# Two adaLN-conditioned layers: spatial-gating MLP, pooling mixer, then RMSNorm

A Trainium2 kernel in Tile, and a series of changes to it. Each change is traced through the code, then its result is given.

The kernel runs two conditioned layers over 2048 tokens and a final RMSNorm, with activations, intermediate products and fused weights passed through DRAM tiles. The matmuls of `v_phase` and `unit` are seven-product Strassen forms; in these and in the plain matmuls of `fuse` and the output projections, each operand is a high and a low float32r part multiplied by `mm3` on TensorE into PSUM banks of one tag. `Stream` loads weights on the sync queue, mostly into `raw` tiles, a few jobs ahead and splits them into nine `pair` slots; `side` is a queue of small norm, modulation and load steps that `do_side` pops between matmul groups. Tile derives the semaphores from the order in which the code traces reads and writes, and hands each tag's slots on in the order of first writes. The correctness of a pacing change therefore rests on which side step has been traced by the time a matmul reads its result, and on which tiles hold a tag's slots.

## The inputs

The reference program's inputs, by name, type and shape:

~~~text
x: float32 [1, 2048, 1024]
c: float32 [1, 1024]
ctx: float32 [1, 256, 1024]
c_ctx: float32 [1024]
ada_w: float32 [2, 1024, 3072]
ada_b: float32 [2, 3072]
norm_g: float32 [2, 1024]
final_g: float32 [1024]
gmlp_w_in: float32 [1, 1024, 6144]
gmlp_vnorm_g: float32 [1, 2048]
gmlp_vnorm_b: float32 [1, 2048]
gmlp_w_s: float32 [1, 8, 128, 128]
gmlp_b_s: float32 [1, 8, 128]
gmlp_w_out: float32 [1, 2048, 1024]
pool_w_in: float32 [1, 1024, 4096]
pool_w_grp: float32 [1, 4, 512, 512]
pool_scale: float32 [1, 2048]
pool_w_out: float32 [1, 2048, 1024]
attn_w_in: float32 [0, 1024, 2560]
attn_sink: float32 [0, 16]
attn_w_out: float32 [0, 1024, 1024]
~~~

## The kernel

This version passes the check below.

~~~python
from collections import deque
from contextlib import ExitStack
from functools import partial
import numpy as np
import concourse.bass as bass
import concourse.tile as tile
from concourse import mybir
from concourse.masks import make_identity
from concourse._compat import with_exitstack
F32 = mybir.dt.float32
F32R = mybir.dt.float32r
AF = mybir.ActivationFunctionType
ALU = mybir.AluOpType
P = 128
D = 1024
L = 2048
KD = D // P
NC = 16
TB = 512
W2 = 2 * TB
WIN = (2, 4, 8, 16)
EPS = 1e-6
SMALL = (("c", KD), ("ada_b0", 24), ("ada_b1", 24), ("norm_g0", KD), ("norm_g1", KD),
         ("vn_g", NC), ("vn_b", NC), ("pool_scale", NC), ("final_g", KD))
NPAIR = 9
LAST = ((W2 - 8, 388), (W2 + 380, 388), (W2 + 768, 256))
class Stream:
    LEAD = 4
    def __init__(self):
        self.jobs, self.ready, self.loaded, self.made, self.ahead = [], {}, 0, 0, 3
    def add(self, *jobs):
        self.jobs.extend(jobs)
        return list(range(len(self.jobs) - len(jobs), len(self.jobs)))
    def make(self, n=1):
        for _ in range(n):
            while self.loaded < min(len(self.jobs), self.made + 1 + self.LEAD):
                load = self.jobs[self.loaded][0]
                if load is not None:
                    load()
                self.loaded += 1
            if self.made < len(self.jobs):
                self.ready[self.made] = self.jobs[self.made][1]()
                self.made += 1
    def get(self, i):
        self.make(max(0, i + self.ahead + 1 - self.made))
        return self.ready[i]
@with_exitstack
def hybrid_kernel(ctx: ExitStack, tc: tile.TileContext, a: dict):
    nc = tc.nc
    cst = ctx.enter_context(tc.tile_pool(name="cst", bufs=1))
    big = ctx.enter_context(tc.tile_pool(name="big", bufs=1))
    pair_pool = ctx.enter_context(tc.tile_pool(name="pair", bufs=NPAIR))
    sp = ctx.enter_context(tc.tile_pool(name="sp", bufs=2))
    ps = ctx.enter_context(tc.tile_pool(name="ps", bufs=8, space=bass.MemoryType.PSUM))
    dram = ctx.enter_context(tc.tile_pool(name="dram", bufs=1, space=bass.MemoryType.DRAM))
    wf_d = dram.tile([8, 2, P, 2, 4, P], F32, name="wf_d")
    t_d = dram.tile([2, 8, 2, P, W2], F32, name="t_d")
    x1_d = dram.tile([KD, P, L], F32, name="x1_d")
    x2_d = dram.tile([KD, P, W2], F32, name="x2_d")
    v_d = dram.tile([2, 8, P, 8, 2 * P], F32, name="v_d")
    y_d = dram.tile([NC, P, L], F32, name="y_d")
    mx_d = dram.tile([NC, P, L], F32, name="mx_d")
    gs_d = dram.tile([NC, P, L], F32, name="gs_d")
    bt_d = dram.tile([8, P, 2 * P], F32, name="bt_d")
    BIG = {"A": 6, "V": 4, "Q": 2, "X": 2}
    def bigtile(tag, dtype=F32R, name="big"):
        return big.tile([P, W2 * 2], dtype, name=name, tag=tag, bufs=BIG[tag])
    wk = None
    WK = {}
    def work(tag, width=512):
        return wk.tile([P, WK[tag][0]], F32, name=tag, tag=tag, bufs=WK[tag][1])[:, 0:width]
    def bank(name="ps"):
        return ps.tile([P, 512], F32, name=name, tag="ps")
    def part(pair, *idx):
        return tuple(t[idx] for t in pair)
    every = slice(None)
    def mm3(out, w, x, first, last, onto=False):
        nc.tensor.matmul(out, w[0], x[0], start=first and not onto, stop=False, skip_group_check=onto)
        nc.tensor.matmul(out, w[0], x[1], start=False, stop=False, skip_group_check=onto)
        nc.tensor.matmul(out, w[1], x[0], start=False, stop=last, skip_group_check=onto)
    def put(pair, src):
        nc.scalar.copy(pair[0], src)
        nc.vector.tensor_sub(pair[1], src, pair[0].bitcast(F32))
    side = deque()
    def do_side(n=1000):
        for _ in range(min(n, len(side))):
            side.popleft()()
    st = Stream()
    def st_load(dst, src):
        st.last = nc.sync.dma_start(dst, src).ins
    def load(dst, src):
        with tc.issue_after(st.last):
            nc.sync.dma_start(dst, src)
    def new_pair():
        return (pair_pool.tile([P, 512], F32R, name="whi", tag="whi"),
                pair_pool.tile([P, 512], F32R, name="wlo", tag="wlo"))
    RAW = {}
    def raw_tile():
        return RAW["pool"].tile([P, W2], F32, name="raw", tag="raw")
    def split(src):
        p = new_pair()
        put(p, src)
        return p
    def half_jobs(src, step=W2):
        box = []
        def load():
            box.append(raw_tile())
            for o in range(0, W2, step):
                st_load(box[0][:, o:o + step], src()[:, o:o + step])
        return (load, lambda: split(box[0][:, 0:512])), (None, lambda: split(box[0][:, 512:W2]))
    def halves(src, step=W2):
        return st.add(*half_jobs(src, step))
    ORDER = (1, 2, 4, 6, 7, 5, 3)
    def unit_jobs(q):
        m = {}
        def load():
            r1, r2 = r = [raw_tile(), raw_tile()]
            for kh in range(2):
                st_load(r[kh], q(kh))
            m["b"] = r1[:, 0:512], r1[:, 512:W2], r2[:, 0:512], r2[:, 512:W2]
        def j1():
            return split(m["b"][0])
        def j2():
            return split(m["b"][2])
        def j4():
            b11, b12, b21, b22 = m["b"]
            nc.vector.tensor_sub(b11, b12, b11)
            m["t2"] = work("t2")
            nc.vector.tensor_sub(m["t2"], b22, b11)
            nc.vector.tensor_sub(b21, b21, m["t2"])
            return split(b21)
        def j7():
            b11, b12, b21, b22 = m["b"]
            nc.vector.tensor_sub(b12, b22, b12)
            return split(b12)
        return [(load, j1), (None, j2), (None, j4), (None, lambda: split(m["t2"])), (None, j7),
                (None, lambda: split(m["b"][0])), (None, lambda: split(m["b"][3]))]
    def unit_jobs_made(m, c, q):
        src = ((q, 0, 0), (q, 1, 0), (t_d, 1, 0), (t_d, 1, 1), (t_d, 0, 1), (t_d, 0, 0), (q, 1, 1))
        jobs, box = [], []
        for i, (t, kh, nh) in enumerate(src):
            o = (i % 2) * 512
            def load(i=i, o=o, t=t, kh=kh, nh=nh):
                if i % 2 == 0:
                    box.append(raw_tile())
                src = t_d[m, c, kh] if t is t_d else q(kh)
                st_load(box[-1][:, o:o + 512], src[:, nh * 512:nh * 512 + 512])
            jobs.append((load, lambda i=i, o=o: split(box[i // 2][:, o:o + 512])))
        return jobs
    def two_units(u, g, mixed):
        n = 3 if mixed else len(ORDER)
        i = st.add(*u[:n], *g[:n], *u[n:], *g[n:])
        m = len(ORDER) + n
        return dict(zip(ORDER, i[:n] + i[2 * n:m])), dict(zip(ORDER, i[n:2 * n] + i[m:]))
    def wf(c, kh):
        return wf_d[c, kh].rearrange("p h k n -> p (h k n)")
    def half_job(src):
        box = []
        def load():
            box.append(raw_tile()[:, 0:512])
            st_load(box[0], src())
        return st.add((load, lambda: split(box[0])))[0]
    def fusion_jobs(g):
        rhs, lhs = [], [[], []]
        for kh in range(2):
            for cc in range(4):
                if kh == 0 and cc % 2 == 0:
                    rhs += halves(lambda cc=cc: a["pool_grp"][g, cc // 2], 512 if g == 0 and cc == 0 else W2)
                lhs[kh].append(half_job(lambda kh=kh, cc=cc: a["pool_wpT"][g, cc, :, kh * 512:kh * 512 + 512]))
        return rhs, lhs
    VORDER = (1, 2, 6, 7, 5, 3, 4)
    def v_jobs():
        out = []
        for n in range(2):
            row, low, last = [None] * 4, [None] * 4, [None] * 4
            both = []
            def first(k, n=n, row=row):
                def load():
                    r = raw_tile()
                    st_load(r, a["g_wv"][n, k])
                    row[k] = r[:, 0:512], r[:, 512:W2]
                return load, lambda: split(row[k][0])
            def second(k, n=n, low=low, both=both):
                def load():
                    if k % 2 == 0:
                        both.append(raw_tile())
                    low[k] = both[-1][:, (k % 2) * 512:(k % 2) * 512 + 512]
                    st_load(low[k], a["g_wv"][n, k + 4, :, 0:512])
                return load, lambda: split(low[k])
            def sixth(k, n=n, row=row, low=low, last=last):
                def load():
                    last[k] = work("s")
                    st_load(last[k], a["g_wv"][n, k + 4, :, 512:W2])
                def make():
                    b11, b12 = row[k]
                    nc.vector.tensor_sub(b11, b12, b11)
                    t2 = work("t2")
                    nc.vector.tensor_sub(t2, last[k], b11)
                    nc.vector.tensor_sub(low[k], low[k], t2)
                    return split(t2)
                return load, make
            def seventh(k, row=row, last=last):
                def make():
                    b12 = row[k][1]
                    nc.vector.tensor_sub(b12, last[k], b12)
                    return split(b12)
                return None, make
            made = {1: first, 2: second, 6: sixth, 7: seventh,
                    5: lambda k, row=row: (None, lambda: split(row[k][0])),
                    3: lambda k, last=last: (None, lambda: split(last[k])),
                    4: lambda k, low=low: (None, lambda: split(low[k]))}
            out.append({pn: st.add(*[made[pn](k) for k in range(4)]) for pn in VORDER})
        return out
    def ug_jobs():
        return [two_units(unit_jobs(lambda kh, c=c: a["g_wu"][c, kh]), unit_jobs(lambda kh, c=c: a["g_wg"][c, kh]), False)
                for c in range(8)]
    def y0_job(c, b):
        box = []
        def load():
            box.append(work("s"))
            st_load(box[0], y_d[c, :, b * TB:(b + 1) * TB])
        return load, lambda: split(box[0])
    def c_jobs(y, w):
        jobs = []
        for c in range(0, NC, 2):
            h = [half_jobs(lambda c=c: w[c]) for c in (c, c + 1)]
            i = st.add(y(c), h[0][0], y(c + 1), h[1][0], h[0][1], h[1][1])
            jobs.append(((i[0], i[2]), (i[1], i[3]), (i[4], i[5])))
        return jobs
    def c0_jobs(b):
        return c_jobs(lambda c: y0_job(c, b), a["g_wo"])
    def y1_job(c, t0, n, pair):
        box = []
        def load():
            for src in (mx_d, gs_d):
                box.append(work("g", n))
                st_load(box[-1], src[c, :, t0:t0 + n])
        def make():
            mx, gs = box
            nc.vector.scalar_tensor_tensor(mx, mx, psc[:, c:c + 1], gs, ALU.mult, ALU.mult)
            p = pair()
            put(p, mx)
            return p
        return load, make
    def c1_jobs(t0, n):
        return c_jobs(lambda c: y1_job(c, t0, n, lambda: part(new_pair(), every, slice(0, n))), a["p_wo"])
    def c2_jobs(t0, n):
        held = []
        def y(c):
            def pair():
                if c % 4 == 0:
                    tag = ("V", "V", "Q", "X")[c // 4]
                    held.append((bigtile(tag), bigtile(tag)))
                return part(held[c // 4], every, slice((c % 4) * 512, (c % 4) * 512 + n))
            return st.add(y1_job(c, t0, n, pair))
        def w(c, h):
            return [half_job(lambda: a["p_wo"][c][:, h * 512:h * 512 + 512])]
        ys, ws = [], [[], []]
        for c in range(NC):
            ys += y(c)
            ws[0] += w(c, 0)
        for c in range(NC):
            ws[1] += w(c, 1)
        return ys, ws
    jf = [fusion_jobs(g) for g in range(4)]
    jv, jug, jc0 = [], [], []
    for b in (0, 2):
        jv.append(v_jobs())
        jug.append(ug_jobs())
        jc0 += [c0_jobs(b), c0_jobs(b + 1)]
    def pg_jobs():
        return [two_units(unit_jobs_made(0, c, partial(wf, c)),
                          unit_jobs_made(1, c, lambda kh, c=c: a["p_wg"][c, kh]), False) for c in range(8)]
    FIRST = ((0, 508), (508, 508))
    jpg = [pg_jobs()]
    jc1 = [c1_jobs(*s) for s in FIRST]
    jpg.append(pg_jobs())
    jc2 = [c2_jobs(*s) for s in LAST]
    l0_stack = ExitStack()
    RAW["pool"] = l0_stack.enter_context(tc.tile_pool(name="raw0", bufs=6))
    wk = l0_stack.enter_context(tc.tile_pool(name="wk0", bufs=1))
    WK.update(g=(512, 9), s=(512, 4), th=(512, 1), t2=(512, 2), ra=(512, 1), x=(512, 2), bw=(3 * P, 1))
    st.ahead = 4
    st.get(0)
    smalls = cst.tile([P, sum(w for _, w in SMALL)], F32, name="smalls")
    nc.gpsimd.dma_start(smalls, a["smalls"])
    small, o = {}, 0
    for name, w in SMALL:
        small[name] = smalls[:, o:o + w]
        o += w
    c_sb, vg, vb, psc, fg = (small[n] for n in ("c", "vn_g", "vn_b", "pool_scale", "final_g"))
    ada_b = [small[f"ada_b{i}"] for i in range(2)]
    norm_g = [small[f"norm_g{i}"] for i in range(2)]
    ident = cst.tile([P, P], F32, name="ident")
    make_identity(nc, ident)
    ones = cst.tile([P, P], F32, name="ones")
    nc.gpsimd.memset(ones, 1.0)
    nhalf = cst.tile([P, 8], F32, name="nhalf")
    nc.gpsimd.memset(nhalf, -0.5)
    for t in (vg, vb, psc):
        nc.gpsimd.tensor_scalar_mul(t, t, 0.5)
    warm = bank("warm")
    for i in range(10):
        nc.tensor.matmul(warm[:, 0:P], ones, ones, start=True, stop=True)
    th8 = cst.tile([P, KD], F32, name="th8")
    nc.scalar.activation(th8, c_sb, AF.Tanh, scale=0.5)
    cond = cst.tile([P, KD], F32, name="cond")
    nc.vector.scalar_tensor_tensor(cond, th8, 1.0, c_sb, ALU.add, ALU.mult)
    nc.vector.tensor_scalar_mul(cond, cond, 0.5)
    mod = [cst.tile([P, 24], F32, name=f"mod{i}") for i in range(2)]
    acol = [cst.tile([P, KD], F32, name=f"acol{i}") for i in range(2)]
    def ahead(n, fetch, places=2):
        got = []
        def get(i):
            while len(got) < min(n, i + 1 + places):
                got.append(fetch(len(got)))
            return got[i]
        return get
    def ada_steps(i, g0, ng, raw, acc_tile):
        box = []
        cols = slice(g0 * P, (g0 + ng) * P)
        def fetch(k):
            r = raw()[:, 0:ng * P]
            load(r, a["ada_w"][i, k, :, cols])
            return r
        row = ahead(KD, fetch, 1)
        def step(k):
            if k == 0:
                box.append(acc_tile())
            acc = box[0][:, 0:ng * P]
            r = row(k)
            if k == 0:
                nc.vector.tensor_scalar_mul(acc, r, cond[:, 0:1])
            else:
                nc.vector.scalar_tensor_tensor(acc, r, cond[:, k:k + 1], acc, ALU.mult, ALU.add)
        def last():
            acc = box[0]
            pm = bank("pm")
            for m in range(ng):
                nc.tensor.matmul(pm[:, m:m + 1], acc[:, m * P:(m + 1) * P], ones[:, 0:1], start=True, stop=True)
            s = slice(g0, g0 + ng)
            nc.vector.tensor_add(mod[i][:, s], pm[:, 0:ng], ada_b[i][:, s])
            if g0 < 16 <= g0 + ng:
                nc.vector.scalar_tensor_tensor(acol[i], mod[i][:, KD:2 * KD], 1.0, norm_g[i], ALU.add, ALU.mult)
        return [partial(row, 0)] + [partial(step, k) for k in range(KD)] + [last]
    def ada_late(i, *gs):
        return [f for g in gs for f in ada_steps(i, g, 4, lambda: work("x"), lambda: work("ra"))]
    def rsqrt(out, v, tmp):
        pw, cols = v.shape
        power = nc.gpsimd.tensor_tensor(out, v, nhalf[:pw, 0:cols], ALU.pow).ins
        nc.vector.tensor_mul(tmp, out, out)
        nc.vector.tensor_mul(tmp, tmp, v)
        nc.vector.tensor_scalar(tmp, tmp, -0.5, 1.5, ALU.mult, ALU.add)
        nc.vector.tensor_mul(out, out, tmp)
        return power
    class Rms:
        def __init__(self, n, acc, sq):
            self.n, self.acc_tag, self.sq_tag = n, acc, sq
        def square(self, x, first):
            n = self.n
            if first:
                self.acc = work(self.acc_tag, n)
                nc.scalar.activation(self.acc, x, AF.Square)
            else:
                sq = work(self.sq_tag, n)
                nc.scalar.activation(sq, x, AF.Square)
                nc.vector.tensor_add(self.acc, self.acc, sq)
        def root(self):
            n = self.n
            nt = (n + P - 1) // P
            pc = bank("pss")
            for t in range(nt):
                w = min(P, n - t * P)
                nc.tensor.matmul(pc[:w, t:t + 1], self.acc[:, t * P:t * P + w], ones[:, 0:1], start=True, stop=True)
            msq = sp.tile([P, 4], F32, name="msq")
            self.r = sp.tile([P, 4], F32, name="r0")
            tmp = sp.tile([P, 4], F32, name="r1")
            for lo_t, hi_t, w in ((0, n // P, P), (n // P, nt, n % P)):
                if hi_t > lo_t:
                    s = slice(lo_t, hi_t)
                    nc.vector.tensor_scalar(msq[:w, s], pc[:w, s], 1.0 / D, EPS, ALU.mult, ALU.add)
                    self.pow = rsqrt(self.r[:w, s], msq[:w, s], tmp[:w, s])
        def diagonals(self):
            n = self.n
            self.dg = []
            for o in range(0, n, P):
                w = min(P, n - o)
                dg = self.acc[:w, o:o + w]
                nc.vector.tensor_scalar_mul(dg, ident[:w, :w], self.r[:w, o // P:o // P + 1])
                self.dg.append(dg)
        def spread(self, keep=False):
            n = self.n
            pr = bank("pr")
            for t, dg in enumerate(self.dg):
                w = min(P, n - t * P)
                nc.tensor.matmul(pr[:, t * P:t * P + w], ones[:w, :], dg, start=True, stop=True)
            if keep:
                self.out = pr[:, 0:n]
                return
            self.out = sp.tile([P, 512], F32, name="rrow", tag="rrow", bufs=2)[:, 0:n]
            nc.scalar.copy(self.out, pr[:, 0:n])
        def steps(self, row):
            def step(d):
                self.square(row(d), d == 0)
            return [partial(step, d) for d in range(KD)] + [self.root, self.diagonals, self.spread]
    def src0(b):
        return lambda d: a["xT"][d, :, b * TB:(b + 1) * TB]
    def src1(b):
        return lambda d: x1_d[d, :, b * TB:(b + 1) * TB]
    def fetched_rms(src, n, acc, sq, wait=0):
        rms = Rms(n, acc, sq)
        def fetch(d):
            x = work(sq, n)
            load(x, src(d))
            return x
        row = ahead(KD, fetch, 1)
        def step(d):
            x = row(d)
            if d == 0:
                rms.square(x, True)
            else:
                nc.scalar.activation(x, x, AF.Square)
                nc.vector.tensor_add(rms.acc, rms.acc, x)
        pause = [lambda: None] * wait
        return rms, ([partial(row, 0)] + [partial(step, d) for d in range(KD)] + pause
                     + [rms.root] + pause + [rms.diagonals] + pause + [rms.spread])
    QN = {"A11": "A", "A12": "A", "A22": "A", "S1": "V", "S3": "V", "S2": "Q", "S4": "X"}
    class Rows:
        def __init__(self, i, src, rms):
            self.i, self.src, self.rms, self.q = i, src, rms, {}
        def quarter(self, name, k):
            if name not in self.q:
                tag = QN[name]
                self.q[name] = (bigtile(tag, name=name), bigtile(tag, name=name))
            return part(self.q[name], every, slice(k * 512, k * 512 + 512))
        def fetch(self, half, d, tile_of):
            x = tile_of()
            load(x, self.src[half](d))
            return x
        def modulate(self, half, d, x):
            i = self.i
            nc.vector.tensor_mul(x, x, self.rms[half].out)
            nc.scalar.activation(x, x, AF.Identity, bias=mod[i][:, d:d + 1], scale=acol[i][:, d:d + 1])
        def half_steps(self, half, rows=None):
            row = rows.__getitem__ if rows is not None else ahead(KD, lambda d: self.fetch(half, d, lambda: work("g")))
            def step(d):
                x = row(d)
                self.modulate(half, d, x)
                put(self.quarter(f"A{half + 1}{d // 4 + 1}", d % 4), x)
            return [partial(row, 0)] + [partial(step, d) for d in range(KD)]
        def sum_steps(self, tile_of):
            xs = {}
            def fetch(k):
                xs[k] = [self.fetch(h, kh * 4 + k, tile_of) for h in range(2) for kh in range(2)]
            def mods(k):
                if k < 3:
                    fetch(k + 1)
                for j, x in enumerate(xs[k]):
                    self.modulate(j // 2, (j % 2) * 4 + k, x)
            def one(k):
                h11, h12, h21, h22 = xs[k]
                for name, x in (("A11", h11), ("A12", h12), ("A22", h22)):
                    put(self.quarter(name, k), x)
                s = h22
                nc.vector.tensor_add(s, h21, h22)
                put(self.quarter("S1", k), s)
            def two(k):
                h11, h12, h21, s = xs[k]
                nc.vector.tensor_sub(s, s, h11)
                put(self.quarter("S2", k), s)
                nc.vector.tensor_sub(h21, h11, h21)
                put(self.quarter("S3", k), h21)
            def three(k):
                h11, h12, h21, s = xs[k]
                nc.vector.tensor_sub(h12, h12, s)
                put(self.quarter("S4", k), h12)
            return [partial(fetch, 0)] + [partial(f, k) for k in range(4) for f in (mods, one, two, three)]
        def rest_steps(self, rows):
            xs = {}
            def fetch(k):
                xs[k] = [self.fetch(1, kh * 4 + k, lambda: work("g")) for kh in range(2)]
            def one(k):
                if k < 3:
                    fetch(k + 1)
                for kh, x in enumerate(xs[k]):
                    self.modulate(1, kh * 4 + k, x)
                put(self.quarter("A22", k), xs[k][1])
            def two(k):
                h21, s = xs[k]
                nc.vector.tensor_add(s, h21, s)
                put(self.quarter("S1", k), s)
                nc.vector.tensor_sub(s, s, rows[k])
                put(self.quarter("S2", k), s)
            def three(k):
                h21 = xs[k][0]
                nc.vector.tensor_sub(h21, rows[k], h21)
                put(self.quarter("S3", k), h21)
            def four(k):
                t, u = work("g"), work("g")
                for x, name in ((t, "A12"), (u, "S2")):
                    hi, lo = self.quarter(name, k)
                    nc.vector.tensor_add(x, hi.bitcast(F32), lo.bitcast(F32))
                nc.vector.tensor_sub(t, t, u)
                put(self.quarter("S4", k), t)
            return ([partial(fetch, 0)] + [partial(f, k) for k in range(4) for f in (one, two, three)],
                    [partial(four, k) for k in range(4)])
        def operand(self, name):
            return [self.quarter(name, k) for k in range(4)]
    NAME = {1: "A11", 6: "S2", 2: "A12", 7: "S3", 4: "A22", 5: "S1", 3: "S4"}
    def unit(rows, idx, dest, done):
        o11, o12, o21, o22 = dest
        held = []
        def step(pn, pace=1):
            w = st.get(idx[pn])
            x = rows.operand(NAME[pn])
            b = bank("pu")
            for k in range(4):
                mm3(b, part(w, every, slice(k * P, (k + 1) * P)), x[k], k == 0, k == 3)
            if pn == 1:
                nc.scalar.copy(o12, b)
            elif pn == 2:
                nc.vector.tensor_add(o11, o12, b)
                done(0)
            elif pn == 4:
                held.append(b)
            elif pn == 6:
                nc.vector.tensor_add(o12, o12, b)
            elif pn == 7:
                nc.vector.tensor_add(o22, o12, b)
                nc.vector.tensor_add(o21, o22, held[0])
                done(2)
            elif pn == 5:
                nc.vector.tensor_add(o22, o22, b)
                nc.vector.tensor_add(o12, o12, b)
                done(3)
            else:
                nc.vector.tensor_add(o12, o12, b)
                done(1)
            do_side(pace)
        return step
    def fuse(g):
        for kh in range(2):
            pf = [bank("pf") for _ in range(4)]
            for cc in range(4):
                x = st.get(rhs_lhs(g)[0][cc])
                w = st.get(rhs_lhs(g)[1][kh][cc])
                for k in range(4):
                    mm3(pf[k], part(w, every, slice(k * P, (k + 1) * P)), x, cc == 0, cc == 3)
                do_side((1, 2, 2, 3)[g])
            for kk in range(4):
                t = work("t2")
                nc.scalar.copy(t, pf[kk])
                nc.scalar.dma_start(
                    wf_d[(g % 2) * 4:(g % 2) * 4 + 4, kh, :, g // 2, kk, :].rearrange("j p n -> p j n"),
                    t.rearrange("p (j n) -> p j n", j=4))
    def rhs_lhs(g):
        return jf[g]
    def sum_quarters(m, c, q):
        box = []
        def fetch():
            for kh in range(2):
                for o in (0, 512):
                    box.append(work("g"))
                    load(box[-1], q(kh)[:, o:o + 512])
        def sums():
            b11, b12, b21, b22 = box
            nc.vector.tensor_sub(b11, b12, b11)
            nc.vector.tensor_sub(b12, b22, b12)
            nc.vector.tensor_sub(b22, b22, b11)
            nc.vector.tensor_sub(b21, b21, b22)
            for j in range(4):
                nc.gpsimd.dma_start(t_d[m, c, j // 2, :, (j % 2) * 512:(j % 2) * 512 + 512], box[j])
        return [fetch, sums]
    def paired(jobs):
        f = [g for t in jobs for g in t]
        return f[:1] + [g for i in range(1, len(f) - 1, 2) for g in (f[i + 1], f[i])] + f[-1:]
    xbig, xb = [], []
    def row_start(d):
        if d == len(xb):
            if d % 4 == 0:
                xbig.append(bigtile("X", F32, "xb"))
            xb.append(xbig[-1][:, (d % 4) * 512:(d % 4) * 512 + 512])
            load(xb[d], src0(0)(d))
        return xb[d]
    def bias_steps():
        box = []
        def fetch():
            box.extend((bigtile("V", F32, "bt"), raw_tile(), raw_tile()))
            load(box[1], a["w_sT"])
            load(box[2], a["b_s"].broadcast_to([P, 8 * P]))
        def make():
            bt, wsT, bsb = box
            nc.gpsimd.tensor_scalar_mul(bsb, bsb, 0.5)
            for q in range(2):
                pw = bank("pw")
                nc.tensor.matmul(pw, ones, wsT[:, q * 512:q * 512 + 512], start=True, stop=True)
                for g in range(4 * q, 4 * q + 4):
                    for c in (2 * g, 2 * g + 1):
                        nc.vector.scalar_tensor_tensor(
                            bt[:, c * P:(c + 1) * P], pw[:, (g % 4) * P:(g % 4 + 1) * P], vb[:, c:c + 1],
                            bsb[:, g * P:(g + 1) * P], ALU.mult, ALU.add)
            nc.gpsimd.dma_start(bt_d.rearrange("g p n -> p g n"), bt.rearrange("p (g n) -> p g n", g=8))
        return [fetch, make]
    rms0 = [Rms(TB, "ra", "x")]
    ada = ada_steps(0, 0, 16, lambda: bigtile("V", F32, "araw"), lambda: bigtile("V", F32, "aacc"))
    rs = rms0[0].steps(row_start)
    rows = Rows(0, [src0(0), src0(1)], rms0)
    rest = lambda: None
    rms, steps = fetched_rms(src0(1), TB, "ra", "x", 2)
    rms0.append(rms)
    side.extend([ada[0], rs[0], rs[1], ada[1], rs[2], rest, ada[2], rs[3], rs[4], ada[3], rs[5], rest, ada[4], rs[6], rs[7], rest, ada[5],
                 rest, ada[6], rs[8], rest, ada[7], rs[9], rest, ada[8], rs[10], ada[9]])
    halfs = rows.half_steps(0, xb)
    two_ways = deque(steps)
    for f in halfs:
        side.append(f)
        for _ in range(2):
            if two_ways:
                side.append(two_ways.popleft())
    side.extend(two_ways)
    late = rows.rest_steps(xb)
    side.extend(bias_steps() + late[0])
    for g in range(4):
        fuse(g)
    while len(side) > len(late[0]):
        do_side(1)
    def v_phase(pb, rows):
        st.ahead = 0
        bst = sp.tile([P, 8, 4, 6], F32, name="bst", tag="bst", bufs=1)
        def finish(i, n, t, src):
            nc.scalar.activation(t, src, AF.Gelu_apprx_tanh)
            nc.vector.bn_stats(bst[:, i, n, :], t)
            nc.gpsimd.dma_start(v_d[pb, 2 * n:2 * n + 2, :, i, :].rearrange("c p n -> p c n"),
                                t.rearrange("p (c n) -> p c n", c=2))
        for n in range(2):
            pa = [bank("pa") for _ in range(4)]
            pv = {}
            o = {}
            for pn in VORDER:
                idx, x = jv[pb][n][pn], rows.operand(NAME[pn])
                for t in range(4):
                    if pn in (1, 6, 7, 4):
                        p, onto = pa[t], pn != 1
                    else:
                        onto = pn == 3
                        if not onto:
                            pv[t] = bank("pv")
                        p = pv[t]
                    for k in range(4):
                        mm3(p, part(x[k], every, slice(t * P, (t + 1) * P)), st.get(idx[k]), k == 0, k == 3, onto)
                    st.make()
                    if pn in (1, 6, 5):
                        o[t, pn] = work("g")
                        nc.scalar.copy(o[t, pn], p)
                    elif pn == 2:
                        nc.vector.tensor_add(o[t, 1], o[t, 1], p)
                        finish(t, 2 * n, o[t, 1], o[t, 1])
                        if t == 3:
                            pv = {}
                    elif pn == 3:
                        nc.vector.tensor_add(o[t, 6], o[t, 6], p)
                        finish(t, 2 * n + 1, o[t, 6], o[t, 6])
                    elif pn == 4:
                        u = work("g")
                        finish(4 + t, 2 * n, u, p)
                    if pn == 5:
                        nc.vector.tensor_add(o[t, 5], o[t, 5], pa[t])
                        finish(4 + t, 2 * n + 1, o[t, 5], o[t, 5])
                    do_side(2 if n == 0 and pn < 3 else 1)
        mv = sp.tile([P, 8, 2], F32, name="mv", tag="mv", bufs=1)
        for i in range(8):
            nc.vector.bn_aggr(mv[:, i, :], bst[:, i].rearrange("p a b -> p (a b)"))
        ve, rs, rt, sh = (sp.tile([P, 8], F32, name=nm, tag=nm, bufs=1) for nm in ("ve", "rs", "rt", "sh"))
        nc.vector.tensor_scalar_add(ve, mv[:, :, 1], EPS)
        rsqrt(rs, ve, rt)
        nc.vector.scalar_tensor_tensor(sh, mv[:, :, 0], -1.0, rs, ALU.mult, ALU.mult)
        return mv, rs, sh
    def spatial(pb, stats):
        mv, rs, sh = stats
        box = {}
        def fetch(c):
            bw = work("bw", 3 * P)
            load(bw[:, 0:P], a["w_sT"][:, c * P:(c + 1) * P])
            load(bw[:, P:3 * P], bt_d[c])
            vt = []
            for h in range(2):
                vt.append(raw_tile())
                load(vt[h], v_d[pb, c, :, 4 * h:4 * h + 4, :].rearrange("p t n -> p (t n)"))
            box[c] = bw, vt
        def normalise(c):
            for i in range(8):
                v = box[c][1][i // 4][:, (i % 4) * 2 * P:(i % 4 + 1) * 2 * P]
                if i % 2:
                    nc.scalar.activation(v, v, AF.Identity, bias=sh[:, i:i + 1], scale=rs[:, i:i + 1])
                else:
                    nc.vector.tensor_scalar(v, v, mv[:, i, 0:1], rs[:, i:i + 1], ALU.subtract, ALU.mult)
        def mix(c):
            bw, vt = box.pop(c)
            out = {}
            for h in range(2):
                for j in range(2):
                    p = bank("psp")
                    for t in range(4):
                        nc.tensor.matmul(p[:, t * P:(t + 1) * P], vt[h][:, t * 2 * P + j * P:t * 2 * P + (j + 1) * P],
                                         bw[:, 0:P], start=True, stop=True)
                    s = work("s")
                    nc.vector.scalar_tensor_tensor(
                        s.rearrange("p (t m) -> p t m", t=4), p.rearrange("p (t m) -> p t m", t=4),
                        vg[:, 2 * c + j:2 * c + j + 1],
                        bw[:, P + j * P:2 * P + j * P].rearrange("p (o m) -> p o m", o=1).broadcast_to([P, 4, P]),
                        ALU.mult, ALU.add)
                    out[2 * h + j] = s
            return out
        return fetch, normalise, mix
    def b_phase0(bb, rows, stats):
        st.ahead = 4
        fetch, normalise, mix = spatial(bb, stats)
        fetch(0)
        normalise(0)
        for c in range(8):
            gu = [work("g") for _ in range(4)]
            u = unit(rows, jug[bb][c][0], gu, lambda j: nc.scalar.activation(gu[j], gu[j], AF.Gelu_apprx_tanh))
            for i, pn in enumerate(ORDER):
                u(pn)
                if i == 3:
                    ss = mix(c)
            for j in (0, 2, 3, 1):
                nc.vector.tensor_mul(ss[j], ss[j], gu[j])
            gt = [work("g") for _ in range(4)]
            def gate(j):
                cc, t0 = 2 * c + j % 2, bb * W2 + (j // 2) * TB
                s, th = ss[j], work("th")
                nc.scalar.activation(th, gt[j], AF.Tanh, scale=0.5)
                nc.vector.scalar_tensor_tensor(th, th, 1.0, gt[j], ALU.add, ALU.mult)
                nc.vector.tensor_mul(s, s, th)
                nc.gpsimd.dma_start(y_d[cc, :, t0:t0 + TB], s)
            g = unit(rows, jug[bb][c][1], gt, gate)
            for i, pn in enumerate(ORDER):
                g(pn)
                if c < 7 and i == 0:
                    fetch(c + 1)
                if c < 7 and i == 3:
                    normalise(c + 1)
        do_side()
    def residual(d, x, po, gate, turns=True):
        g = gate[:, 16 + d:17 + d]
        if d % 2 == 0 or not turns:
            nc.vector.scalar_tensor_tensor(x, po, g, x, ALU.mult, ALU.add)
        else:
            t = work("th", x.shape[1])
            nc.scalar.activation(t, po, AF.Copy, scale=g)
            nc.vector.tensor_add(x, x, t)
    def c_phase(jobs, t0, n, x_src, gate, tag, store):
        st.ahead = 4
        po = []
        pace = (len(side) + NC - 5) // (NC - 4)
        def fetch(d):
            x = work("x" if d % 4 < 2 else tag, n)
            load(x, x_src[d, :, t0:t0 + n])
            return x
        row = ahead(KD, fetch, 4)
        for c2, (iy, *iw) in enumerate(jobs):
            for d in range(KD):
                if c2 == 0:
                    po.append(bank("po"))
                for j in range(2):
                    w, y = st.get(iw[d // 4][j]), st.get(iy[j])
                    mm3(po[d][:, 0:n], part(w, every, slice((d % 4) * P, (d % 4 + 1) * P)), y,
                        c2 + j == 0, c2 + j == NC // 2)
                if d % 4 == 3:
                    do_side(pace)
            if c2 == NC // 2 - 2:
                row(0)
        for d in range(KD):
            x = row(d)
            residual(d, x, po[d][:, 0:n], gate)
            nc.gpsimd.dma_start(store[d, :, t0:t0 + n], x)
    def c_phase0(b):
        c_phase(jc0[b], b * TB, TB, a["xT"], mod[0], "s", x1_d)
    tsum = [sum_quarters(1, c, lambda kh, c=c: a["p_wg"][c, kh]) for c in range(8)]
    tsum += [sum_quarters(0, c, partial(wf, c)) for c in range(8)]
    side.extend(late[1])
    stats = v_phase(0, rows)
    do_side()
    rms0 = []
    for b in (2, 3):
        rms, steps = fetched_rms(src0(b), TB, "ra", "x", 5)
        rms0.append(rms)
        side.extend(steps)
    side.extend(ada_late(0, 16, 20) + ada_late(1, 0, 4, 8))
    b_phase0(0, rows, stats)
    rows = Rows(0, [src0(2), src0(3)], rms0)
    side.extend(paired(tsum[0:6]))
    c_phase0(0)
    side.extend(rows.sum_steps(lambda: work("g")))
    c_phase0(1)
    do_side()
    stats = v_phase(1, rows)
    rms1 = []
    for b in (0, 1):
        rms, steps = fetched_rms(src1(b), TB, "ra", "x", 8)
        rms1.append(rms)
        side.extend(steps)
    side.extend(ada_late(1, 12, 16, 20))
    b_phase0(1, rows, stats)
    side.extend(paired(tsum[6:16]))
    c_phase0(2)
    rows = Rows(1, [src1(0), src1(1)], rms1)
    side.extend(rows.sum_steps(lambda: work("g")))
    c_phase0(3)
    do_side()
    l0_stack.close()
    RAW["pool"] = ctx.enter_context(tc.tile_pool(name="raw1", bufs=4))
    wk = ctx.enter_context(tc.tile_pool(name="wk1", bufs=1))
    WK.update(pc=(1048, 3), sw=(1048, 2), g=(512, 6), th=(512, 1), ra=(512, 1), x=(512, 3))
    keep = cst.tile([P, NC, 16], F32, name="keep")
    edge_l = cst.tile([P, 4, 8], F32, name="edge_l")
    edge_r = cst.tile([P, 4, 8], F32, name="edge_r")
    for i, w in enumerate(WIN):
        for t in range(w // 2):
            nc.gpsimd.memset(edge_l[:, i, t:t + 1], w / (t + w // 2))
        for t in range(w // 2 - 1):
            nc.gpsimd.memset(edge_r[:, i, t:t + 1], w / (w - 1 - t))
    def pool_steps(bb, c, pc):
        lo, no = (16, W2 - 8) if bb == 0 else (8, W2 + 8)
        gi = c // 4
        win = WIN[gi]
        box = [pc, 1, lo - win // 2 + 1, lo + no + win // 2 - 1]
        steps = []
        def add():
            cur, width, a0, a1 = box
            dst = work("sw", 1048)
            if width == 1:
                nc.vector.tensor_add(dst[:, a0:a1], cur[:, a0 - 1:a1 - 1], cur[:, a0:a1])
            else:
                hh = width // 2
                a0, a1 = a0 + hh, a1 - hh
                nc.vector.tensor_add(dst[:, a0:a1], cur[:, a0 - hh:a1 - hh], cur[:, a0 + hh:a1 + hh])
            box[:] = [dst, 2 * width, a0, a1]
        def last():
            cur = box[0]
            if bb == 0:
                nc.vector.tensor_mul(cur[:, lo:lo + win // 2], cur[:, lo:lo + win // 2], edge_l[:, gi, :win // 2])
            elif win > 2:
                e, m = lo + no, win // 2 - 1
                nc.vector.tensor_mul(cur[:, e - m:e], cur[:, e - m:e], edge_r[:, gi, :m])
            mx = cur[:, lo:lo + no]
            nc.vector.scalar_tensor_tensor(mx, mx, 1.0 / win, pc[:, lo:lo + no], ALU.mult, ALU.subtract)
            t0 = 0 if bb == 0 else W2 - 8
            nc.gpsimd.dma_start(mx_d[c, :, t0:t0 + no], mx)
        w = 1
        while w < win:
            steps.append(add)
            w *= 2
        return steps + [last]
    def b_phase1(bb, rows):
        st.ahead = 4
        for c in range(8):
            pcs = [work("pc", 1048) for _ in range(2)]
            for pc, cc in zip(pcs, (c, c + 8)):
                if bb == 0:
                    nc.gpsimd.memset(pc[:, 0:16], 0.0)
                else:
                    nc.gpsimd.tensor_copy(pc[:, 0:16], keep[:, cc, :])
                    nc.gpsimd.memset(pc[:, 1040:1048], 0.0)
            dest = [pcs[j % 2][:, 16 + (j // 2) * TB:16 + (j // 2) * TB + TB] for j in range(4)]
            def pooled(j):
                if j == 1 or j == 2:
                    i = j % 2
                    cc = c + 8 * i
                    if bb == 0:
                        nc.gpsimd.tensor_copy(keep[:, cc, :], pcs[i][:, 1024:1040])
                    side.extendleft(reversed(pool_steps(bb, cc, pcs[i])))
            u = unit(rows, jpg[bb][c][0], dest, pooled)
            for pn in ORDER:
                u(pn)
            gt = [work("g") for _ in range(4)]
            def gate(j):
                cc, t0 = c + 8 * (j % 2), bb * W2 + (j // 2) * TB
                th = work("th")
                nc.scalar.activation(th, gt[j], AF.Tanh, scale=0.5)
                nc.vector.scalar_tensor_tensor(gt[j], th, 1.0, gt[j], ALU.add, ALU.mult)
                nc.gpsimd.dma_start(gs_d[cc, :, t0:t0 + TB], gt[j])
            g = unit(rows, jpg[bb][c][1], gt, gate)
            for pn in ORDER:
                g(pn, 2)
        do_side()
    def final_out(rms, x, d, t0, n, eng):
        nc.vector.scalar_tensor_tensor(x, x, fg[:, d:d + 1], rms.out, ALU.mult, ALU.mult)
        eng.dma_start(a["out"][d, :, t0:t0 + n], x)
    b_phase1_side = []
    rms1 = []
    for b in (2, 3):
        rms, steps = fetched_rms(src1(b), TB, "ra", "x", 8)
        rms1.append(rms)
        b_phase1_side += steps
    side.extend(b_phase1_side)
    b_phase1(0, rows)
    rows = Rows(1, [src1(2), src1(3)], rms1)
    wide = []
    def half_wide():
        if not wide:
            t = work("pc", 1048)
            wide.extend((t[:, 524:524 + 512], t[:, 0:512]))
        return wide.pop()
    sums = rows.sum_steps(half_wide)
    side.extend(sums[:8])
    c_phase(jc1[0], *FIRST[0], x1_d, mod[1], "g", x2_d)
    side.extend(sums[8:])
    c_phase(jc1[1], *FIRST[1], x1_d, mod[1], "g", x2_d)
    def final_steps(t0, n):
        src = lambda d: x2_d[d, :, t0:t0 + n]
        rms, steps = fetched_rms(src, n, "ra", "x", 5)
        def fetch(d):
            x = work("x", n)
            load(x, src(d))
            return x
        row = ahead(KD, fetch)
        return steps + [(lambda d=d: final_out(rms, row(d), d, t0, n, nc.gpsimd)) for d in range(KD)]
    for s in FIRST:
        side.extend(final_steps(*s))
    b_phase1(1, rows)
    st.ahead = 4
    for j, (t0, n) in enumerate(LAST):
        iy, iw = jc2[j]
        tiles = [work(tag, 1048) for tag in ("pc", "pc", "pc", "sw")]
        xt = [tiles[d // 2][:, (d % 2) * n:(d % 2) * n + n] for d in range(KD)]
        rms = Rms(n, "ra", "x")
        last = j == len(LAST) - 1
        for dh in range(2):
            for d in range(4 * dh, 4 * dh + 4):
                nc.scalar.dma_start(xt[d], x1_d[d, :, t0:t0 + n])
            po = [bank("po") for _ in range(4)]
            for c in range(0, NC, 2):
                for i in range(4):
                    for cc in (c, c + 1):
                        mm3(po[i][:, 0:n], part(st.get(iw[dh][cc]), every, slice(i * P, (i + 1) * P)), st.get(iy[cc]),
                            cc == 0, cc == NC - 1)
                    if i % 2:
                        do_side(1)
            for i in range(4):
                d = 4 * dh + i
                residual(d, xt[d], po[i][:, 0:n], mod[1], not last)
                rms.square(xt[d], d == 0)
        do_side()
        engs = (nc.sync, nc.scalar) if last else (nc.gpsimd, nc.gpsimd)
        pause = [] if last else [lambda: None] * 3
        side.extend(pause + [rms.root] + pause + [rms.diagonals] + pause + [partial(rms.spread, last)]
                    + [partial(final_out, rms, xt[d], d, t0, n, engs[d % 2]) for d in range(KD)])
    do_side()
def _layouts(i):
    def cols(v):
        return v.reshape(-1, P).T
    w = i["gmlp_w_in"][0]
    pw = i["pool_w_in"][0]
    def quarters(m):
        return m.reshape(2, 4, P, 2, 8, P).transpose(4, 0, 2, 3, 1, 5).reshape(8, 2, P, W2)
    def neighbours(m):
        return m.reshape(2, 4, P, 8, 2, P).transpose(3, 0, 2, 4, 1, 5).reshape(8, 2, P, W2)
    r = {
        "xT": i["x"][0].T.reshape(KD, P, L),
        "ada_w": i["ada_w"].reshape(2, KD, P, 3 * D),
        "g_wu": neighbours(w[:, 0:2048]),
        "g_wv": w[:, 2048:4096].reshape(8, P, 2, W2).transpose(2, 0, 1, 3),
        "g_wg": neighbours(w[:, 4096:6144]),
        "g_wo": i["gmlp_w_out"][0].reshape(NC, P, D),
        "w_sT": i["gmlp_w_s"][0].transpose(2, 0, 1).reshape(P, 8 * P),
        "b_s": i["gmlp_b_s"][0].reshape(1, 8 * P),
        "pool_wpT": pw[:, 0:2048].T.reshape(4, 4, P, W2),
        "pool_grp": i["pool_w_grp"][0].reshape(4, 2, 2, P, 512).transpose(0, 1, 3, 2, 4).reshape(4, 2, P, W2),
        "p_wg": quarters(pw[:, 2048:4096]),
        "p_wo": i["pool_w_out"][0].reshape(NC, P, D),
    }
    s = {"c": i["c"][0], "vn_g": i["gmlp_vnorm_g"][0], "vn_b": i["gmlp_vnorm_b"][0],
         "pool_scale": i["pool_scale"][0], "final_g": i["final_g"]}
    for j in range(2):
        s[f"ada_b{j}"], s[f"norm_g{j}"] = i["ada_b"][j], i["norm_g"][j]
    r["smalls"] = np.concatenate([cols(s[name]) for name, _ in SMALL], axis=1)
    return r
def kernel(**inputs):
    import numpy as _np
    import concourse.bacc as _bacc
    import concourse.tile as _tile
    from concourse import mybir as _mybir
    from concourse.bass_utils import run_bass_kernel_spmd as _run
    nc = _bacc.Bacc("TRN2", target_bir_lowering=False, num_devices=1, dynamic_dma_scratch_size=4096)
    arrays, aps = {}, {}
    for name, v in _layouts({k: _np.asarray(v) for k, v in inputs.items()}).items():
        v = _np.ascontiguousarray(v)
        arrays[f"in_{name}"] = v
        aps[name] = nc.dram_tensor(f"in_{name}", v.shape, _mybir.dt.from_np(v.dtype), kind="ExternalInput").ap()
    aps["out"] = nc.dram_tensor("out_0", (KD, P, L), F32, kind="ExternalOutput").ap()
    with _tile.TileContext(nc) as tc:
        hybrid_kernel(tc, aps)
    r = _run(nc, [arrays], core_ids=[0])
    out = r.results[0]["out_0"]
    return _np.ascontiguousarray(out.reshape(D, L).T)[None]
~~~

## The check

Each version is built for the chip and then run in the instruction-level simulator with its race detector on. The run must end, and the outputs must be finite and agree with the reference within bounds. A version can fail by a data race (a PSUM bank conflict among them), a semaphore race, a deadlock, NaN or inf, wrong values, a read of memory that it has not written, or a refusal by the build. The simulator fills memory that was never written with NaN and refuses most reads of bytes that still belong to an earlier tile. Tile gives a tile its slot at its first write; tiles of one tag take their slots in the order in which the code first writes them, while other ready work may be reordered; a deadlock over slots is found when the kernel is built.

## Change 1, to the kernel above

~~~diff
--- before.py
+++ after.py
@@ -622,8 +622,6 @@
     side.extend(bias_steps() + late[0])
     for g in range(4):
         fuse(g)
-    while len(side) > len(late[0]):
-        do_side(1)
     def v_phase(pb, rows):
         st.ahead = 0
         bst = sp.tile([P, 8, 4, 6], F32, name="bst", tag="bst", bufs=1)
@@ -666,7 +664,7 @@
                     if pn == 5:
                         nc.vector.tensor_add(o[t, 5], o[t, 5], pa[t])
                         finish(4 + t, 2 * n + 1, o[t, 5], o[t, 5])
-                    do_side(2 if n == 0 and pn < 3 else 1)
+                    do_side(1)
         mv = sp.tile([P, 8, 2], F32, name="mv", tag="mv", bufs=1)
         for i in range(8):
             nc.vector.bn_aggr(mv[:, i, :], bst[:, i].rearrange("p a b -> p (a b)"))
~~~

The change deletes the loop that ran `side` down to `len(late[0])` entries after the `fuse` calls, and makes `v_phase` pop one side step per bank throughout. Two things are to be checked: whether every quarter of `S2` is written by `rest_steps` before `v_phase` reads it at `pn` 6, and whether the nine `g` slots are released in the order in which side steps and `v_phase` claim them.

`side` holds 27 entries from its first list, 27 from `halfs` and `two_ways`, 2 from `bias_steps()` and 13 from `late[0]`: 69. `fuse` pops 8 × (1 + 2 + 2 + 3) = 64. Five remain, fewer than 13, so the deleted loop had no trip. With `late[1]`, nine stand in line: `two(2)`, `three(2)`, `one(3)`, `two(3)`, `three(3)`, `four(0)` to `four(3)`. The four banks of `pn` 1 pop through `two(3)`, which puts the last quarter of `S2`; `pn` 6 comes third in `VORDER` and finds all four. `three(3)` and `four(3)` are popped by the end of the first bank of `pn` 6, ahead of the reads of `S3` at `pn` 7 and `S4` at `pn` 3.

The four fetches claim eight `g` tiles within `fuse`, where `two` and `three` of `k` 0 and 1 end four. `pn` 1 adds four `o[t, 1]`, so at most eight are live in nine slots. `two` and `three` of `k` 2 and 3 end the fetched ones without a new `g` tile, `finish` at `pn` 2 ends the `o[t, 1]`, and each `four` ends its own two. The four `o[t, 6]` last until `pn` 3 and leave five slots. No last reader waits for a later claim.

Verdict: it passes the check.

Result: the version passed the check.

## Change 2, on top of change 1

~~~diff
--- before.py
+++ after.py
@@ -546,7 +546,7 @@
                 w = st.get(rhs_lhs(g)[1][kh][cc])
                 for k in range(4):
                     mm3(pf[k], part(w, every, slice(k * P, (k + 1) * P)), x, cc == 0, cc == 3)
-                do_side((1, 2, 2, 3)[g])
+                do_side(1 if g < 3 else 2)
             for kk in range(4):
                 t = work("t2")
                 nc.scalar.copy(t, pf[kk])
~~~

The change lowers the number of side steps that `fuse` pops per `cc` from 1, 2, 2, 3 to 1, 1, 1, 2 across the four groups. Two things are to be checked: whether all quarters of `A11` and `A12` are written by `half_steps` before `v_phase` reads them at `pn` 1 and 2, and whether all quarters of `S2` are written before `pn` 6 reads them.

`fuse` now pops 8 × (1 + 1 + 1 + 2) = 40 steps. The first list of `side` takes 27, which leaves 13 of the interleaved run, where every third entry comes from `halfs`. Those 13 hold `halfs[0]` to `halfs[4]`: the row access and `step(0)` to `step(3)`, which put the four quarters of `A11`. So `pn` 1 reads written data. Its four banks pop two RMS steps, `step(4)` and one more RMS step, so only quarter 0 of `A12` is put. The first bank of `pn` 2 then runs `k` over all four quarters. `step(5)`, the writer of quarter 1, is popped only after the second bank, so the matmul at `k` 1 reads bytes of `A12` that nothing has written.

For `S2`, eight steps have been popped when `pn` 6 starts. Six interleaved entries and both `bias_steps` still stand before `late[0]`, so no quarter of `S2` is written either. That is a second fault, but `VORDER` puts 2 ahead of 6, and the read of `A12` is met first.

Verdict: it reads memory that it has not written, or goes out of bounds.

Result: the version read memory that it had not written, or went out of bounds.

~~~text
RuntimeError: Attempt to read data for sbuf tensor A12_1155 (id: 245) accessed memory that's uninitialized
~~~

## Change 3, on top of change 1

~~~diff
--- before.py
+++ after.py
@@ -279,7 +279,7 @@
     l0_stack = ExitStack()
     RAW["pool"] = l0_stack.enter_context(tc.tile_pool(name="raw0", bufs=6))
     wk = l0_stack.enter_context(tc.tile_pool(name="wk0", bufs=1))
-    WK.update(g=(512, 9), s=(512, 4), th=(512, 1), t2=(512, 2), ra=(512, 1), x=(512, 2), bw=(3 * P, 1))
+    WK.update(g=(512, 9), s=(512, 4), th=(512, 1), t2=(512, 2), ra=(512, 1), x=(512, 2), bw=(3 * P, 2))
     st.ahead = 4
     st.get(0)
     smalls = cst.tile([P, sum(w for _, w in SMALL)], F32, name="smalls")
~~~

The change gives the `bw` tag of the `wk0` pool two buffers of `3 * P` floats instead of one. Two things are to be checked: whether `wk0` with its larger `bw` fits in each SBUF partition beside the other open pools and the DMA scratch, and whether `mix(c)` reads the `bw` tile that `fetch(c)` filled when `fetch(c + 1)` follows.

A `work` tile of 512 floats takes 2 KiB per partition. `wk0` has 9 for `g`, 4 for `s`, 1 for `th`, 2 for `t2`, 1 for `ra` and 2 for `x`: 38 KiB. Each `bw` adds 1.5 KiB, so two make 41 KiB where one made 39.5.

The Trainium skill, on its page "SBUF — State Buffer", gives 224 KiB of active memory per partition, and `dynamic_dma_scratch_size=4096` takes 4. `big` has 14 tiles of 8 KiB, 112; `pair` 18 of 2 KiB, 36; `raw0` 6 of 4 KiB, 24. `sp` needs a little over 5 KiB, and `cst`, open for the whole kernel and so also holding `keep` and the edges, about 3.09. That leaves less than 40 KiB. 39.5 fits; 41 does not.

As for the reads, `box` is keyed by `c`, and `mix(c)` stands in the `u` loop, ahead of `fetch(c + 1)` in the `g` loop, so `mix` reads its own `bw`. The pool `wk0` itself cannot be placed.

Verdict: the build refuses it.

Result: the version was refused by the build.

~~~text
ValueError: Not enough space for pool "wk0" with 41 kb per partition, max_allocated=0 in MemoryType.SB. There was 39.625 kb per partition left
  Pool allocated at kernel.py:281
  line 992, in kernel: hybrid_kernel(tc, aps)
~~~
